# A change to a kernel

A Trainium2 kernel in Tile for eight cores. Each change is traced through the code before it is run; then its result is given, and at the end why.

## The inputs

From the reference program:

~~~python
D_MODEL = 2048
BATCH = 1
SEQ = 256
DEPTH = 1
DIFF_HEADS = 8
DIFF_QK_DIM = 64
DIFF_V_DIM = 2 * DIFF_QK_DIM
DIFF_DIM = DIFF_HEADS * DIFF_V_DIM
Q_BLOCK = 128
RWKV_HEADS = 16
RWKV_HEAD_DIM = 64
RWKV_DIM = RWKV_HEADS * RWKV_HEAD_DIM
DECAY_LORA = 64
AAA_LORA = 64
GATE_LORA = 160
RWKV_IN = 3 * RWKV_DIM + 2 * DECAY_LORA + 2 * AAA_LORA + GATE_LORA
N_MEM = 256
MEM_HEADS = 4
MEM_HEAD_DIM = 256
MEM_DIM = MEM_HEADS * MEM_HEAD_DIM
N_BRANCH = 3
BRANCH_DIM = 1024
D_FF = 5632
CONV_WIDTH = 3
N_IN = 3 * DIFF_DIM + RWKV_IN + MEM_DIM + N_BRANCH * D_MODEL
NORM_EPS = 1e-6
LNX_EPS = 64e-5
kernel_name = "hybrid_diffattn_rwkv7_memxattn_convglu_encoder"
_first_inputs = setup_float32
_narrow_inputs = setup_float32
~~~

The reference program's inputs, by name, type and shape, before any split over the cores:

~~~text
x: bfloat16 [1, 256, 2048]
mem: bfloat16 [1, 256, 2048]
attn_norm_g: bfloat16 [1, 2048]
w_in: bfloat16 [1, 2048, 13728]
diff_qk_g: bfloat16 [1, 2, 2, 64]
diff_lambda: bfloat16 [1, 4, 64]
diff_subln_g: bfloat16 [1, 128]
rwkv_mu: bfloat16 [1, 2, 3488]
rwkv_w0: bfloat16 [1, 2, 1024]
rwkv_w2: bfloat16 [1, 2, 64, 1024]
rwkv_a0: bfloat16 [1, 2, 1024]
rwkv_a2: bfloat16 [1, 2, 64, 1024]
rwkv_g2: bfloat16 [1, 160, 1024]
rwkv_k_k: bfloat16 [1, 1024]
rwkv_k_a: bfloat16 [1, 1024]
rwkv_r_k: bfloat16 [1, 16, 64]
rwkv_lnx_g: bfloat16 [1, 1024]
rwkv_lnx_b: bfloat16 [1, 1024]
mem_norm_g: bfloat16 [1, 2048]
w_mem_kv: bfloat16 [1, 2048, 2048]
mem_qk_g: bfloat16 [1, 2, 256]
w_branch: bfloat16 [1, 3, 1024, 2048]
w_out: bfloat16 [1, 2048, 2048]
ffn_norm_g: bfloat16 [1, 2048]
w_ffn_up: bfloat16 [1, 2048, 11264]
ffn_conv_w: bfloat16 [1, 3, 5632]
ffn_conv_b: bfloat16 [1, 5632]
w_ffn_down: bfloat16 [1, 5632, 2048]
~~~

## The kernel

This version passes the check below. Parts that the changes do not touch are left out, as marked.

~~~python
import numpy as np
import ml_dtypes
from concourse import mybir, bass
BF = mybir.dt.bfloat16
F32 = mybir.dt.float32
AF = mybir.ActivationFunctionType
OP = mybir.AluOpType
AX = mybir.AxisListType
ALL8 = ("core_a", "core_b", "hbm")
GROUPS = [list(range(8))]
DECAY = float(np.exp(-0.5))
def input_shard_spec():
    return {
        "rwkv_w0": (None, None, ALL8),
        "rwkv_w2": (None, None, None, ALL8),
        "rwkv_a0": (None, None, ALL8),
        "rwkv_a2": (None, None, None, ALL8),
        "rwkv_g2": (None, None, ALL8),
        "rwkv_k_k": (None, ALL8),
        "rwkv_k_a": (None, ALL8),
        "rwkv_r_k": (None, ALL8, None),
        "rwkv_lnx_g": (None, ALL8),
# ... lines 23 to 29 left out
def _consts():
# ... lines 31 to 51 left out
    cols["ma16"] = cols["ma"] * np.tile(b16, (1, 2))
# ... lines 53 to 55 left out
    cols["scan"] = np.tile(np.concatenate([(tt % 64 != 0), (tt % 64 != 63)])[None], (128, 1)).astype(float)
# ... lines 57 to 62 left out
def kernel(tc, ins, outs):
# ... lines 64 to 76 left out
    ENG = mybir.EngineType
    es = contextlib.ExitStack()
    with es:
# ... lines 80 to 82 left out
        def w4(shape, name, dt=BF):
            return wp.tile(shape, dt, tag="w4", bufs=11, name=name)
        def w8(shape, name, dt=BF):
            return wp.tile(shape, dt, tag="w8", bufs=9, name=name)
        def T(shape, name, dt=BF):
            return kp.tile(shape, dt, name=name)
        def E1(shape, name, dt=BF):
            return kp.tile(shape, dt, tag="e1", bufs=7, name=name)
        def E2(shape, name, dt=BF):
            return kp.tile(shape, dt, tag="e2", bufs=6, name=name)
        def scr(shape, name, dt=F32, bufs=4):
            return kp.tile(shape, dt, tag="scr", bufs=bufs, name=name)
        def t8(nm):
            return kp.tile([128, 8, 64], BF, tag="t1", bufs=17, name=nm)
        def ps(tag, shape, name, dt=F32):
            return pp.tile(shape, dt, tag=tag, bufs={"pj": 2, "at": 2, "rw": 4}[tag], name=name)
        def lora_off(pid):
            o = pid * 64 - ((pid + 2) // 8) * 32 - ((pid + 1) // 8) * 64
            return o.with_bounds(min_val=0, max_val=352)
        hist = []
        def wdma(o, i, after=None):
            ins_ = nc.sync.dma_start(out=o, in_=i)
            if after is not None:
                tc.add_manual_dep(
# ... lines 107 to 111 left out
            if len(hist) >= 3:
                tc.add_manual_dep(
# ... lines 114 to 119 left out
        def wsplit(o, i, n=2):
            k = o.shape[1]
            st = k // n
            for q in range(n):
                wdma(o[:, q * st : (q + 1) * st], i[:, q * st : (q + 1) * st])
        V, S, G, TE = nc.vector, nc.scalar, nc.gpsimd, nc.tensor
# ... lines 126 to 128 left out
        def C(n, lo=0, hi=None):
            o, w = coff[n]
            return cb[:, o + lo : o + (w if hi is None else hi)]
# ... lines 132 to 154 left out
        cnt = {"A": 8, "B": 0, "C": 0}
        def prow(name, grp, srcs, eng=None):
            t_ = {"A": rA, "B": rB, "C": rC}[grp]
            pcol[name] = (grp, cnt[grp])
            for src in srcs:
                n_, w_ = src.shape
                (eng or G).dma_start(out=t_[cnt[grp] : cnt[grp] + n_, 0:w_], in_=src)
                cnt[grp] += n_
        wl = w4([128, 16, 64], "w_lora")
        wdma(wl[:], win[:, :, bass.ds(lora_off(pid_s) + 6144, 64)])
        wr = {}
        def wload(nm, src, w=128):
            wr[nm] = (w4 if w == 128 else w8)([128, 16, w], "w_" + nm)
            wsplit(wr[nm], src)
        def wcol(c0):
            return win[:, :, bass.ds(pid_s * 128 + c0, 128)]
# ... lines 171 to 198 left out
        def PCV(a_, i):
            o_ = (2 + 5 * a_ + i if i < 5 else 17 + a_) if a_ < 3 else 20 + i
            return pfC[:, o_ : o_ + 1]
# ... lines 202 to 228 left out
        ident = C("ident")
        I32 = mybir.dt.int32
        def newton(ss, n, scale, eps, nm, tok=None):
            v = T([128, n], nm + "_v", F32)
            y_ = T([128, n], nm + "_y", F32)
            t_ = T([128, n], nm + "_t", F32)
            if tok is None:
                V.tensor_scalar(v[:], ss, scale, eps, op0=OP.mult, op1=OP.add if eps > 1e-20 else OP.max)
            else:
                V.scalar_tensor_tensor(v[:], ss, scale, tok[0], op0=OP.mult, op1=OP.mult)
                V.tensor_scalar(v[:], v[:], eps, None, op0=OP.add)
            V.tensor_scalar(
# ... lines 241 to 243 left out
            for _ in range(2):
                V.tensor_tensor(t_[:], y_[:], y_[:], op=OP.mult)
                V.scalar_tensor_tensor(t_[:], t_[:], -0.5, v[:], op0=OP.mult, op1=OP.mult)
                V.scalar_tensor_tensor(y_[:], t_[:], 1.5, y_[:], op0=OP.add, op1=OP.mult)
            if tok is not None:
                V.tensor_tensor(y_[:], y_[:], tok[1], op=OP.mult)
            return y_
        def rowsum(po_, sq, nh):
            o_, _ = coff["bones"]
            r_ = C("ones", 0, 1) if nh == 1 else cb[:, o_ : o_ + 128 : 64]
            TE.matmul(po_, sq, r_, start=True, stop=True)
        def bcast(po_, col):
            TE.matmul(po_, col.broadcast_to([128, 128]), identf[:], start=True, stop=True)
        def bcast_heads(po_, cols, nm):
            ex = T([128, 4, 64], nm + "_ex", F32)
            V.tensor_copy(ex[:], cols.unsqueeze(2).broadcast_to([128, 4, 64]))
            for i in range(2):
                TE.matmul(
                    po_[:, 128 * i : 128 * i + 128], ex[:, 2 * i : 2 * i + 2, :].rearrange("p a b -> p (a b)"),
                    identf[:], start=True, stop=True,
                )
        def bc2(ap):
            return ap.unsqueeze(1).broadcast_to([128, 2, 256])
        def proj(po, w, c0, n, act_t):
            for kt in range(16):
                TE.matmul(po, w[:, kt, c0 : c0 + n], act_t[:, kt, :], start=kt == 0, stop=kt == 15)
        def send(cc, sem, dst, src, pat="R p f -> S p R f"):
            inc = cc.remote_dma_broadcast_einops(dst, src, remote_sem=sem, repeat=pat)
            cc.wait_inc(sem, inc, acquire=[dst])
# ... lines 273 to 292 left out
        xpt = []
        for kg in range(4):
            pt = ps("rw", [128, 4, 256], "xpt", BF)
            xpt.append(pt)
            for j in range(4):
                kt = 4 * kg + j
                for i in range(2):
                    TE.transpose(pt[:, j, 128 * i : 128 * i + 128], xt[i][:, 128 * kt : 128 * kt + 128], ident)
            V.tensor_tensor(
                xg[:, 4 * kg : 4 * kg + 4, :], pt[:],
                ga_f[:, 4 * kg : 4 * kg + 4].unsqueeze(2).broadcast_to([128, 4, 256]), op=OP.mult,
            )
        xs2 = T([128, 2], "xs2", F32)
# ... lines 306 to 311 left out
        xraw = w4([128, 16, 128], "xraw")
        def xraw_part(kg):
            act(xraw[:, 4 * kg : 4 * kg + 4, :], xpt[kg][:, :, bass.ds(half_a * 128, 128)], AF.Copy)
        for kg in range(2):
            xraw_part(kg)
        po = ps("pj", [128, 256], "po_l")
        proj(po[0:64, :], wl, 0, 64, xg)
        prA = ps("at", [128, 16], "prA", BF)
# ... lines 320 to 328 left out
        def PF(n, i=0, w=1):
            grp, o = pcol[n]
            return {"A": pfA, "B": pfB, "C": pfC}[grp][:, o + i : o + i + w]
        V.tensor_copy(rb_x[:], pbc[:])
        muc = T([128, 4], "muc", F32)
        V.tensor_tensor(muc[:], pfA[:, 0:4], pfA[:, 4:8], op=OP.add)
        V.tensor_scalar(muc[:], muc[:], -1.0, 1.0, op0=OP.mult, op1=OP.add)
        def mixa(po, n, c0_, bi):
            pb = pbuf[bi]
            V.tensor_tensor(pb[0:n, 1:257], po, rb_x[0:n, :], op=OP.mult)
            t_ = scr([128, 256], "mixt")
            act(t_[0:n], pb[0:n, 1:257], AF.Copy, scale=c0_)
            return pb, t_
        def mixb(dst, pbt, n, m0_, m1_):
            pb, t_ = pbt
            V.scalar_tensor_tensor(t_[0:n], pb[0:n, 0:256], m0_, t_[0:n], op0=OP.mult, op1=OP.add)
            V.scalar_tensor_tensor(dst, pb[0:n, 2:258], m1_, t_[0:n], op0=OP.mult, op1=OP.add)
        def mix(dst, po, n, m0_, m1_, c0_, bi):
            mixb(dst, mixa(po, n, c0_, bi), n, m0_, m1_)
        lmine = T([64, 256], "lmine")
        mix(lmine[:], po[0:64, :], 64, pfA[0:64, 0:1], pfA[0:64, 4:5], muc[0:64, 0:1], 0)
        (s_,) = c0.sems
        send(c0, s_, gl[:], lmine[:])
        col0.__exit__(None, None, None)
        kah = T([128, 1], "kah", F32)
        V.tensor_scalar(kah[:], PF("ka"), -1.0, 1.0, op0=OP.mult, op1=OP.add)
        w0h = T([128, 4], "w0h", F32)
        V.tensor_scalar(w0h[:], PF("w0", 0, 4), 0.5, None, op0=OP.mult)
        rsx2 = T([128, 2], "rsx2", F32)
        V.tensor_tensor(rsx2[:], rs_x[:], rs_x[:], op=OP.mult)
        half = pid_v % 2
        rsq_x = T([128, 2], "rsq_x", F32)
        V.tensor_copy(rsq_x[:, 0:1], rs_x[:, bass.ds(half, 1)])
        V.tensor_copy(rsq_x[:, 1:2], rsx2[:, bass.ds(half, 1)])
        xq2 = w8([128, 2, 16, 128], "xq2")
        xq, xql = xq2[:, 0], xq2[:, 1]
        for kg in range(2, 4):
            xraw_part(kg)
        sd = C("dist").rearrange("p (a b) -> p a b", a=2)
        nlam = T([128, 1], "nlam", F32)
        lsum = T([128, 2], "lsum", F32)
        def lam1():
            lpr = T([128, 2, 64], "lpr", F32)
            l4 = lamt[:].rearrange("p (a b c) -> p a b c", a=2, b=2)
            V.tensor_tensor(lpr[:], l4[:, :, 0, :], l4[:, :, 1, :], op=OP.mult)
            V.reduce_sum(lsum[:], lpr[:], axis=AX.X)
        def lam2():
            act(lsum[:], lsum[:], AF.Exp)
        def lam3():
            V.tensor_tensor(nlam[:], lsum[:, 1:2], lsum[:, 0:1], op=OP.subtract)
            V.tensor_scalar(nlam[:], nlam[:], -0.2, None, op0=OP.add)
            V.tensor_scalar(C("dist"), C("dist"), slope[:], None, op0=OP.mult)
        def lo4(dst, raw, g_, hi):
            lt = kp.tile([128, 4, 128], F32, tag="lt", bufs=1, name="lt")
            G.tensor_tensor(lt[:], raw, g_.unsqueeze(2).broadcast_to([128, 4, 128]), op=OP.mult)
            G.tensor_tensor(dst, lt[:], hi, op=OP.subtract)
        def xqs():
            for kg in range(4):
                s4 = slice(4 * kg, 4 * kg + 4)
                lo4(xql[:, s4, :], xraw[:, s4, :], ga_b[:, s4], xq[:, s4, :])
        pok = ps("pj", [128, 256], "po_k")
        proj(pok[:], wr["k"], 0, 128, xg)
        mk_ = mixa(pok[:], 128, muc[:, 2:3], 1)
        V.tensor_copy(xq, xg[:, :, bass.ds(half * 128, 128)])
        kT = T([128, 256], "t_k")
        mixb(kT[:], mk_, 128, pfA[:, 2:3], pfA[:, 6:7])
        kkr = T([128, 256], "kkr")
        V.tensor_scalar(kkr[:], kT[:], PF("kk"), None, op0=OP.mult)
        ksq = scr([128, 256], "ksq", BF)
        act(ksq[:], kkr[:], AF.Square)
        por = ps("pj", [128, 256], "po_r")
        proj(por[:], wr["r"], 0, 128, xg)
        mr_ = mixa(por[:], 128, muc[:, 1:2], 0)
        pk = ps("at", [128, 2, 2], "pk")
        for i in range(2):
            rowsum(pk[:, i, :], ksq[:, 128 * i : 128 * i + 128], 2)
        pov = ps("pj", [128, 256], "po_v")
        def vproj(h_):
            for kt in range(8 * h_, 8 * h_ + 8):
                TE.matmul(pov[:], wr["v"][:, kt, :], xg[:, kt, :], start=kt == 0, stop=kt == 15)
        vproj(0)
        rT = T([128, 256], "t_r")
        mixb(rT[:], mr_, 128, pfA[:, 1:2], pfA[:, 5:6])
        H, L = [], []
        tok = {}
        st_ = {"pj": 0, "t": 31.0}
        LAT = {0: 0.0, 1: 1.0, 2: 1.7, 3: 2.8, 6: 5.0, 8: 5.0}
        AVAIL = {"w_dq": 32.5, "w_dk": 35.5, "w_mt": 37.0, "w_mk": 40.5, "w_mv": 43.5, "w_mq": 46.5, "w_dv": 49.5, "wg0": 53.0, "wg2": 56.0, "wg1": 59.0}
        def ready(pre):
            return all((tok.get(p, 1e9) if p not in AVAIL else AVAIL[p]) <= st_["t"] for p in pre)
        def HP(f, pre=(), opens=False, done=None, grp=None, dur=1.05):
            H.append((f, pre, opens, done, grp, dur))
        def LC(*steps):
            L.append([list(steps), 0.0])
        def F(n=1, dt=0.9):
            st_["t"] += dt
            for _ in range(n):
                held = set()
                for i, (f, pre, opens, done, grp, dur) in enumerate(H):
                    if grp not in held and ready(pre) and not (opens and st_["pj"] >= 2):
                        H.pop(i)
                        st_["pj"] += 1 if opens else 0
                        f()
                        st_["t"] += dur
                        if done:
                            tok[done] = st_["t"]
                        break
                    if grp is not None:
                        held.add(grp)
                ran = 0
                for c in L:
                    if ran < 2 and c[0] and c[1] <= st_["t"] and ready(c[0][0][1]):
                        f, pre, done, wait = c[0].pop(0)
                        f()
                        c[1] = st_["t"] + LAT[wait]
                        if done:
                            tok[done] = c[1]
                        ran += 1
        def left():
            return bool(H) or any(c[0] for c in L)
        def mm_pieces(name, shape, mms, step, pre=(), dur=1.05, pres=None):
            for a in range(0, len(mms), step):
                def run(a=a):
                    if a == 0:
                        st_[name] = ps("pj", shape, name)
                    for i in range(a, min(a + step, len(mms))):
                        o_, l_, r_, st, sp = mms[i]
                        TE.matmul(o_(st_[name]), l_, r_, start=st, stop=sp)
                HP(run, pre + ((pres(a),) if pres else ()), a == 0, name if a + step >= len(mms) else None, name, dur)
        def closes(f):
            def g():
                f()
                st_["pj"] -= 1
            return g
        mg_ = w4([128, 16, 128], "mg")
        lo = w4([128, 16, 128], "lo")
        raw = w4([128, 16, 128], "raw")
        mss = T([128, 4], "mss", F32)
        def mtr(kg):
            pt = ps("at", [128, 8, 128], "mpt", BF)
            for j in range(8):
                kt = 8 * kg + j
                TE.transpose(pt[:, j, :], mt[:, 128 * kt : 128 * kt + 128], ident)
            act(raw[:, 8 * kg : 8 * kg + 8, :], pt[:], AF.Copy)
        def mhi(kg):
            s4 = slice(4 * kg, 4 * kg + 4)
            V.tensor_tensor(
                mg_[:, s4, :], raw[:, s4, :], gm_b[:, s4].unsqueeze(2).broadcast_to([128, 4, 128]), op=OP.mult
            )
            lo4(lo[:, s4, :], raw[:, s4, :], gm_b[:, s4], mg_[:, s4, :])
        xqs()
        tok["xq"] = 46.0
        LC((lam1, (), None, 2), (lam2, (), None, 2), (lam3, (), "lam", 1))
        wg, wb, wo_l = {}, {}, []
        def late_loads():
            for n in (0, 2, 1):
                wg[n] = w8([128, 16, 256], f"wg{n}")
                wsplit(wg[n], win[:, :, bass.ds(pid_s * 256 + 7584 + 2048 * n, 256)])
            for n in (0, 2, 1):
                wb[n] = w4([128, 8, 256], f"wb{n}")
                wdma(wb[n][:], ins["w_branch"][0, n].rearrange("(k p) n -> p k n", p=128))
            wo_l.append(w8([128, 16, 256], "wo"))
            wsplit(wo_l[0], ins["w_out"][0].rearrange("(k p) n -> p k n", p=128))
            wdma(xres[:], x0[:, bass.ds(pid_s * 256, 256)].rearrange("(t p) d -> p t d", p=128))
        og, mgt, kv, box = [], [], [], {}
        def open1():
            kv.append(w8([128, 8, 2, 128], "kng", F32))
            kv.append(w4([128, 8, 256], "vg"))
            og[:] = [w4([128, 8, 256], f"og{n}") for n in range(3)]
            box["col1"] = tc.collective(
                replica_groups=GROUPS, shared_outs=[og[0][:], og[1][:], og[2][:], kv[0][:], kv[1][:]], sems=5
            )
            box["c1"] = box["col1"].__enter__()
        def msq(q):
            sq = scr([128, 512], "msq", BF)
            act(sq[:], mt[:, 512 * q : 512 * q + 512], AF.Square, accum_out=mss[:, q : q + 1])
        def k0():
            ms2 = T([128, 1], "ms2", F32)
            V.reduce_sum(ms2[:], mss[:], axis=AX.X)
            st_["rs_m"] = newton(ms2[:], 1, 1.0 / 2048, 1e-6, "rsm")
            r2 = T([128, 1], "rsm2", F32)
            V.tensor_tensor(r2[:], st_["rs_m"][:], st_["rs_m"][:], op=OP.mult)
            st_["rsm2"] = r2
        LC(*[(lambda q=q: msq(q), ("mtr1",), None, 1) for q in range(4)], (k0, (), "k0", 2))
        mm_pieces("pqk", [128, 2, 256], [
            ((lambda po, a_=a_: po[:, a_, :]), wr[nm][:, kt, :], xg[:, kt, :], kt == 0, kt == 15)
            for a_, nm in enumerate(("dq", "dk")) for kt in range(16)], 8, pres=lambda a: ("w_dq", "w_dk")[a // 16])
        LC((lambda: late_loads(), ("mhi3",), None, 1))
        for kg in range(2):
            HP(lambda kg=kg: mtr(kg), ("w_mt",), done=f"mtr{kg}", dur=0.6)
        LC(*[(lambda kg=kg: mhi(kg), (f"mtr{kg // 2}", "prb"), f"mhi{kg}", 1) for kg in range(4)], (lambda: None, (), None, 6), (lambda: None, (), "mlo", 1))
        dqf = T([128, 3, 256], "dqf", F32)
        dqz, dkn = dqf[:, 0:2, :], dqf[:, 2, :]
        G.memset(dqz, 0.0)
        def d1():
            pqk = st_["pqk"]
            dsq = scr([128, 2, 256], "dsq", BF)
            act(dsq[:], pqk[:], AF.Square)
            for m in range(2):
                s = slice(64 * m, 64 * m + 64)
                act(dqz[s, m, :], pqk[s, 0, :], AF.Copy, scale=gq8[s])
            st_["dsq"] = dsq
        gq8 = T([128, 1], "gq8", F32)
        sub8 = T([128, 1], "sub8", F32)
        mqf = T([128, 4], "mqf", F32)
        gfh = T([128, 2], "gfh", F32)
        def d2():
            pss = ps("at", [128, 4, 2], "pss")
            for a_ in range(2):
                for i in range(2):
                    rowsum(pss[:, 2 * a_ + i, :], st_["dsq"][:, a_, 128 * i : 128 * i + 128], 2)
            tk = T([128, 2, 8], "dtok", F32)
            for i, src in enumerate((rsx2, rs_x)):
                V.tensor_copy(
                    tk[:, i, :].rearrange("p (a i m) -> p a i m", a=2, i=2),
                    src[:].unsqueeze(1).unsqueeze(3).broadcast_to([128, 2, 2, 2]),
                )
            st_["drs"] = newton(pss[:].rearrange("p a b -> p (a b)"), 8, 1.0 / 64, 1e-6, "drs", (tk[:, 0, :], tk[:, 1, :]))
        def d3():
            pdk = ps("at", [128, 256], "pdk")
            bcast_heads(pdk, st_["drs"][:, 4:8], "drs")
            tk_ = scr([128, 256], "dktmp")
            act(tk_[:], st_["pqk"][:, 1, :], AF.Copy, scale=PF("dqk", 1))
            V.tensor_tensor(dkn, tk_[:], pdk[:], op=OP.mult)
        LC((d1, ("pqk", "prb"), None, 1), (d2, (), None, 3), (closes(d3), (), "dqk", 2))
        mm_pieces("pmv", [128, 256], [
            ((lambda po: po[:]), mg_[:, kt, :], wr["mv"][:, kt, :], kt == 0, kt == 15) for kt in range(16)], 8, ("mhi3", "w_mv"))
        mvl = T([128, 256], "mvl")
        def mv1():
            act(mvl[:], st_["pmv"][:], AF.Copy, scale=st_["rs_m"][:])
            send(box["c1"], box["c1"].sems[4], kv[1][:], mvl[:])
        LC((closes(mv1), ("pmv", "k0", "open1"), "mv", 6))
        mm_pieces("pmk", [128, 2, 128], [
            ((lambda po, fh=fh: po[:, fh, :]), wr["mk"][:, kt, 128 * fh : 128 * fh + 128], (mg_, lo)[q][:, kt, :],
             q == 0 and kt == 0, q == 1 and kt == 15)
            for fh in range(2) for q in range(2) for kt in range(16)], 16, ("mhi3", "w_mk"), pres=lambda a: "mlo" if a // 16 % 2 else "mhi3")
        def k1():
            sq = scr([128, 2, 128], "mksq", BF)
            act(sq[:], st_["pmk"][:], AF.Square)
            tk_ = scr([128, 2, 128], "mktmp")
            for fh in range(2):
                act(tk_[:, fh, :], st_["pmk"][:, fh, :], AF.Copy, scale=mqf[:, 2 + fh : 3 + fh])
            st_["mksq"], st_["mkt"] = sq, tk_
        def k2():
            pmr = ps("at", [128, 1], "pmr")
            for fh in range(2):
                TE.matmul(pmr[:], st_["mksq"][:, fh, :], C("ones", 0, 1), start=fh == 0, stop=fh == 1)
            st_["mrk"] = newton(pmr[:], 1, 1.0 / 256, 1e-6, "mrk", (st_["rsm2"][:], st_["rs_m"][:]))
        knl = T([128, 2, 128], "knl", F32)
        def k3():
            pmb = ps("at", [128, 128], "pmb")
            bcast(pmb[:], st_["mrk"][:])
            V.tensor_tensor(knl[:], st_["mkt"][:], pmb[:].unsqueeze(1).broadcast_to([128, 2, 128]), op=OP.mult)
            send(box["c1"], box["c1"].sems[3], kv[0][:].rearrange("p r a t -> p r (a t)"), knl[:].rearrange("p a t -> p (a t)"))
        LC((closes(k1), ("pmk", "k0"), None, 1), (k2, (), None, 3), (k3, ("open1",), "mk", 6))
        LC((lambda: open1(), ("mhi3",), "open1", 0))
        mm_pieces("pmq", [128, 2, 128], [
            ((lambda po, fh=fh: po[:, fh, :]), wr["mq"][:, kt, 128 * fh : 128 * fh + 128], (xq, xql)[q][:, kt, :],
             q == 0 and kt == 0, q == 1 and kt == 15)
            for fh in range(2) for q in range(2) for kt in range(16)], 16, ("xq", "w_mq"))
        mqn = T([128, 2, 128], "mqn", F32)
        def q1():
            sq = scr([128, 2, 128], "mqsq", BF)
            act(sq[:], st_["pmq"][:], AF.Square)
            for fh in range(2):
                act(mqn[:, fh, :], st_["pmq"][:, fh, :], AF.Copy, scale=mqf[:, fh : fh + 1])
            st_["mqsq"] = sq
        def q2():
            pmr = ps("at", [128, 1], "pmr2")
            for fh in range(2):
                TE.matmul(pmr[:], st_["mqsq"][:, fh, :], C("ones", 0, 1), start=fh == 0, stop=fh == 1)
            st_["mrq"] = newton(pmr[:], 1, 1.0 / 256, 1e-6, "mrq", (rsq_x[:, 1:2], rsq_x[:, 0:1]))
        LC((closes(q1), ("pmq",), None, 1), (q2, (), "mq", 3))
        mm_pieces("pvv", [128, 2, 128], [
            ((lambda po, i=i: po[:, i, :]), xg[:, kt, 128 * i : 128 * i + 128], wr["dv"][:, kt, :], kt == 0, kt == 15)
            for i in range(2) for kt in range(16)], 16, ("w_dv",))
        dv = T([128, 2, 128], "dv")
        def dv1():
            for i in range(2):
                act(dv[:, i, :], st_["pvv"][:, i, :], AF.Copy, scale=rs_x[:, i : i + 1])
        LC((closes(dv1), ("pvv",), "dv", 1))
        aT = E1([128, 2, 256], "aT")
        def da1(qt):
            p_ = ps("at", [128, 2, 256], "pss2")
            for m in range(2):
                TE.matmul(p_[:, m, :], dqz[:, m, 128 * qt : 128 * qt + 128], dkn, start=True, stop=True)
            st_["pss2"] = p_
# ... lines 616 to 629 left out
        def da3(qt):
            e_, mx = st_["de"], st_["dmx"]
            V.reciprocal(mx[:, 4:6], mx[:, 2:4])
            V.tensor_tensor(mx[:, 5:6], mx[:, 5:6], nlam[:], op=OP.mult)
            V.tensor_scalar(e_[:, 0, :], e_[:, 0, :], mx[:, 4:5], None, op0=OP.mult)
            at_ = kp.tile([128, 256], BF, tag="ap", bufs=2, name=f"at_{qt}")
            V.scalar_tensor_tensor(at_[:], e_[:, 1, :], mx[:, 5:6], e_[:, 0, :], op0=OP.mult, op1=OP.add)
            st_["at"] = at_
        def da4(qt):
            pT = ps("at", [128, 2, 128], "paT", BF)
            for kt in range(2):
                TE.transpose(pT[:, kt, :], st_["at"][:, 128 * kt : 128 * kt + 128], ident)
            act(aT[:, :, 128 * qt : 128 * qt + 128], pT[:], AF.Copy)
        def da5():
            pod = ps("at", [128, 256], "pod")
            for kt in range(2):
                TE.matmul(pod[:], dv[:, kt, :], aT[:, kt, :], start=kt == 0, stop=kt == 1)
            osq = scr([128, 256], "osq", BF)
            act(osq[:], pod[:], AF.Square)
            od = scr([128, 256], "od")
            act(od[:], pod[:], AF.Copy, scale=sub8[:])
            st_["od"], st_["osq"] = od, osq
        def da6():
            pos = ps("at", [128, 2], "pos")
            for i in range(2):
                rowsum(pos[:, i : i + 1], st_["osq"][:, 128 * i : 128 * i + 128], 1)
            st_["orr"] = newton(pos[:], 2, 1.0 / 128, 1e-6, "orr")
        o_df = T([128, 256], "o_df")
        def da7():
            ors = ps("at", [128, 256], "ors")
            for i in range(2):
                bcast(ors[:, 128 * i : 128 * i + 128], st_["orr"][:, i : i + 1])
            V.tensor_tensor(o_df[:], st_["od"][:], ors[:], op=OP.mult)
            send(box["c1"], box["c1"].sems[0], og[0][:], o_df[:])
        LC(*[(lambda f=f, qt=qt: f(qt), ("dqk", "lam"), None, w) for qt in range(2) for f, w in ((da1, 1), (da2, 3), (da3, 2), (da4, 1))],
           (da5, ("dv",), None, 1), (da6, (), None, 3), (da7, ("open1",), "og0", 8))
        pair_t = (pid_t // 2) * 2
# ... lines 667 to 678 left out
            st_["me"], st_["mmx"] = e_, mx
        def ma2():
            mx = st_["mmx"]
            V.reciprocal(mx[:, 2:3], mx[:, 1:2])
            pr_ = kp.tile([128, 256], BF, tag="ap", bufs=2, name="mpr")
            V.tensor_scalar(pr_[:], st_["me"][:], mx[:, 2:3], None, op0=OP.mult)
            st_["mpr"] = pr_
        pair_a = (pid_a // 2) * 2
        mv = T([128, 2, 256], "mv")
        def ma3():
            act(mv[:], kv[1][:, bass.ds(pair_a, 2), :], AF.Copy)
            pT = ps("at", [128, 2, 128], "pmT", BF)
            for kt in range(2):
                TE.transpose(pT[:, kt, :], st_["mpr"][:, 128 * kt : 128 * kt + 128], ident)
            mT = T([128, 2, 128], "mT")
            act(mT[:], pT[:], AF.Copy)
            st_["mT"] = mT
        def ma4():
            pom = ps("at", [128, 2, 128], "pom")
            for fh in range(2):
                for kt in range(2):
                    TE.matmul(pom[:, fh, :], mv[:, kt, 128 * fh : 128 * fh + 128], st_["mT"][:, kt, :], start=kt == 0, stop=kt == 1)
            o_mm = T([128, 256], "o_mm")
            act(o_mm[:], pom[:].rearrange("p a b -> p (a b)"), AF.Copy)
            send(box["c1"], box["c1"].sems[2], og[2][:], o_mm[:])
        LC((ma1, ("mk", "mq"), None, 3), (ma2, (), None, 2), (ma3, ("mv",), None, 1), (ma4, (), "og2", 8))
        tgt = T([128, 3, 2, 256], "tgt")
        def gate_e(n, j):
            z_ = scr([128, 256], "zg")
            V.tensor_tensor(z_[:], st_[f"pg{n}{j}"][:], rb_x[:], op=OP.mult)
            act(tgt[:, n, j, :], z_[:], AF.Tanh, scale=0.5)
        for n in (0, 2):
            for j in range(2):
                for a in range(2):
                    def run(n=n, j=j, a=a):
                        if a == 0:
                            st_[f"pg{n}{j}"] = ps("pj", [128, 256], "pgate")
                        for kt in range(8 * a, 8 * a + 8):
                            TE.matmul(st_[f"pg{n}{j}"][:], wg[n][:, kt, 128 * j : 128 * j + 128], xg[:, kt, :], start=kt == 0, stop=kt == 15)
                    HP(run, (f"wg{n}",), a == 0, f"pg{n}{j}" if a else None, f"pg{n}{j}")
                LC((closes(lambda n=n, j=j: gate_e(n, j)), (f"pg{n}{j}",), f"tg{n}{j}", 1))
        def gate1_mm(th, j):
            sl = slice(128 * th, 128 * th + 128)
            if j == 0:
                st_[f"pg1{th}"] = ps("pj", [128, 2, 128], "pgate1")
            for kt in range(16):
                TE.matmul(st_[f"pg1{th}"][:, j, :], wg[1][:, kt, 128 * j : 128 * j + 128], xg[:, kt, sl], start=kt == 0, stop=kt == 15)
        def gate1_e(th):
            sl = slice(128 * th, 128 * th + 128)
            z_ = scr([128, 2, 128], "zg1")
            V.tensor_tensor(z_[:], st_[f"pg1{th}"][:], rb_x[:, sl].unsqueeze(1).broadcast_to([128, 2, 128]), op=OP.mult)
            act(tgt[:, 1, :, sl], z_[:], AF.Tanh, scale=0.5)
        for j in range(2):
            HP(lambda j=j: gate1_mm(0, j), ("wg1",), j == 0, "pg10" if j else None, "pg10")
        LC((closes(lambda: gate1_e(0)), ("pg10",), "tg10", 1))
        msum = E2([128, 2, 256], "msum", F32)
        def branch(n, th, first):
            sl = slice(128 * th, 128 * th + 128)
            pb2 = ps("pj", [128, 2, 128], "pbr")
            for j in range(2):
                for k_ in range(8):
                    if n == 2:
                        r_ = og[2][:].rearrange("p r (a t) -> p r a t", a=2)[:, 2 * (k_ // 2) + th, k_ % 2, :]
                    else:
                        r_ = og[n][:, k_, sl]
                    TE.matmul(pb2[:, j, :], wb[n][:, k_, 128 * j : 128 * j + 128], r_, start=k_ == 0, stop=k_ == 7)
            if first:
                V.scalar_tensor_tensor(msum[:, :, sl], tgt[:, n, :, sl], 1.0, pb2[:], op0=OP.add, op1=OP.mult)
            else:
                t_ = scr([128, 2, 128], "gt")
                V.scalar_tensor_tensor(t_[:], tgt[:, n, :, sl], 1.0, pb2[:], op0=OP.add, op1=OP.mult)
                V.tensor_tensor(msum[:, :, sl], msum[:, :, sl], t_[:], op=OP.add)
        for n in (0, 2):
            HP(lambda n=n: branch(n, 0, n == 0), (f"og{n}", f"tg{n}0", f"tg{n}1"))
        def prb():
            prB = ps("at", [128, 32], "prB", BF)
            TE.transpose(prB[:, 0:nB], rB[0:nB, :], cb[0:nB, 0:nB])
            V.tensor_copy(pfB[:, 0:nB], prB[:, 0:nB])
            V.tensor_copy(gm_b[:], PF("gm", 0, 16))
            V.tensor_scalar(gq8[:], PF("dqk"), 0.125, None, op0=OP.mult)
            V.tensor_scalar(sub8[:], PF("sub"), 0.8, None, op0=OP.mult)
            V.tensor_scalar(mqf[:, 0:2], PF("mqk", 0, 2), 1.0 / 16, None, op0=OP.mult)
            V.tensor_copy(mqf[:, 2:4], PF("mqk", 2, 2))
        def prc():
            prC = ps("at", [128, 32], "prC", BF)
            TE.transpose(prC[:], rC[:], cb[0:32, 0:32])
            V.tensor_copy(pfC[:], prC[:])
            V.tensor_scalar(gfh[:], PF("gf", 0, 2), 0.5, None, op0=OP.mult)
        LC((prc, ("mq",), None, 1))
        L.insert(0, L.pop())
        LC((prb, (), "prb", 1))
        L.insert(0, L.pop())
        krs = newton(pk[:].rearrange("p a b -> p (a b)"), 4, 1.0, 1e-24, "krs")
        tw = T([64, 2, 256], "tw")
        act(tw[:], gl[:, 0:2, :], AF.Tanh)
        th1 = E2([128, 2, 256], "th1", F32)
        ta = E1([128, 2, 256], "ta")
        pz = ps("at", [128, 2, 256], "pz")
        for d in range(2):
            TE.matmul(pz[:, d, :], wls[:, d, :], tw[:, d, :], start=True, stop=True)
        pa = ps("at", [128, 2, 256], "pa")
        for d in range(2):
            TE.matmul(pa[:, d, :], wls[:, 2 + d, :], gl[:, 2 + d, :], start=True, stop=True)
        vproj(1)
        pkb = ps("rw", [128, 256], "pkb")
        bcast_heads(pkb, krs[:], "krs")
        for d in range(2):
            act(th1[:, d, :], pz[:, d, :], AF.Tanh, scale=0.5, bias=w0h[:, d : d + 1])
        for d in range(2):
            act(ta[:, d, :], pa[:, d, :], AF.Tanh, scale=0.5, bias=w0h[:, 2 + d : 3 + d])
        Lc = E2([128, 2, 256], "Lc", F32)
        scn = C("scan")
        V.tensor_scalar(th1[:, 0, :], th1[:, 0, :], 1.0, None, op0=OP.add)
        V.tensor_tensor_scan(Lc[:, 0, :], scn[:, 0:256], th1[:, 0, :], 0.0, op0=OP.mult, op1=OP.add)
        V.tensor_scalar(th1[:, 1, :], th1[:, 1, :], 1.0, None, op0=OP.add)
        V.tensor_tensor_scan(
            Lc[:, 1, :][:, ::-1], scn[:, 256:512][:, ::-1], th1[:, 1, :][:, ::-1], 0.0, op0=OP.mult, op1=OP.add
        )
        kkn = T([128, 256], "kkn")
        V.tensor_tensor(kkn[:], kkr[:], pkb[:], op=OP.mult)
        Pi = E1([128, 2, 256], "Pi")
        iP = E1([128, 2, 256], "iP")
        for d in range(2):
            act(iP[:, d, :], Lc[:, d, :], AF.Exp, scale=DECAY / 2)
            act(Pi[:, d, :], Lc[:, d, :], AF.Exp, scale=-DECAY / 2)
        V.tensor_scalar(ta[:], ta[:], 0.5, 0.5, op0=OP.mult, op1=OP.add)
        kdir = E1([128, 2, 256], "kdir")
        V.tensor_scalar(kdir[:], ta[:], PF("ka"), kah[:], op0=OP.mult, op1=OP.add)
        V.tensor_tensor(ta[:], ta[:], bc2(kkn[:]), op=OP.mult)
        def fl2(t):
            return t[:].rearrange("p a b -> p (a b)")
        BE, KA = t8("BE"), t8("KA")
        V.tensor_tensor(fl2(BE), fl2(ta), fl2(iP), op=OP.mult)
        AR = E2([128, 8, 2, 64], "AR")
        kk4 = kkn[:].rearrange("p (n t) -> p n t", t=64)
        for d in range(2):
            e_ = slice(0, 1) if d == 0 else slice(63, 64)
            act(AR[:, 4 * d : 4 * d + 4, 0, e_], kk4[:, :, e_], AF.Copy)
        for d in range(2):
            a_, pv_ = AR[:, 4 * d : 4 * d + 4, 0, :], Pi[:, d, :].rearrange("p (n t) -> p n t", t=64)
            lo_, hi_ = slice(0, 63), slice(1, 64)
            V.tensor_tensor(
                a_[:, :, hi_ if d == 0 else lo_], pv_[:, :, lo_ if d == 0 else hi_], kk4[:, :, hi_ if d == 0 else lo_], op=OP.mult
            )
            V.tensor_tensor(AR[:, 4 * d : 4 * d + 4, 1, :], pv_, rT[:].rearrange("p (n t) -> p n t", t=64), op=OP.mult)
        mv_ = mixa(pov[:], 128, muc[:, 3:4], 1)
        vT = T([128, 256], "t_v")
        mixb(vT[:], mv_, 128, pfA[:, 3:4], pfA[:, 7:8])
        F(4)
        def smm(dst, lf, rf, extra=None, plist=range(8)):
            for p in plist:
                for h in range(2):
                    s = slice(64 * h, 64 * h + 64)
                    TE.matmul(dst(p)[s], lf(p)[s], rf(p)[s], start=True, stop=extra is None)
                    if extra is not None:
                        lf2, rf2 = extra
                        TE.matmul(dst(p)[s], lf2(p)[s], rf2(p)[s], start=False, stop=True)
        def tr64(dst, src, plist=range(8)):
            for p in plist:
                for h in range(2):
                    s = slice(64 * h, 64 * h + 64)
                    TE.transpose(dst(p)[s], src(p)[s], cb[s, coff["ident"][0] + 64 * h : coff["ident"][0] + 64 * h + 64])
        def b8(n):
            return C(n).unsqueeze(1).broadcast_to([128, 8, 64])
        mg = C("mg")
        ma = C("ma")
        NM = E2([128, 8, 128], "NM")
        KM = E2([128, 8, 128], "KM")
        def gram_mm(L_, d):
            pg = ps("rw", [128, 4, 128], "pg")
            smm(lambda p: pg[:, p - 4 * d, :], lambda p: L_[:, p, :],
                lambda p: AR[:, p, :, :].rearrange("q a b -> q (a b)"), plist=range(4 * d, 4 * d + 4))
            return pg
        def gram_ev(dst, d, pg):
            V.tensor_tensor(
                dst[:, 4 * d : 4 * d + 4, :], pg[:],
                mg[:, 128 * d : 128 * d + 128].unsqueeze(1).broadcast_to([128, 4, 128]), op=OP.mult,
            )
        An = t8("An")
        N0, A0, L1, L1T, L2T = t8("N0"), t8("A0"), t8("L1"), t8("L1T"), t8("L2T")
        X, TX = t8("X0"), t8("TX0")
        def msk(n, d):
            return C(n)[:, 64 * d : 64 * d + 64].unsqueeze(1).broadcast_to([128, 4, 64])
# ... lines 862 to 868 left out
        N_ = NM[:, :, 0:64]
        def early1():
            for d in range(2):
                V.tensor_tensor(An[:, 4 * d : 4 * d + 4, :], pA[:, 4 * d : 4 * d + 4, :], msk("ma", d), op=OP.mult)
            V.tensor_tensor(TX[:], b8("i64"), A0[:], op=OP.subtract)
            V.tensor_tensor(X[:], b8("i64"), N0[:], op=OP.subtract)
        def early2():
            for d in range(2):
                gram_ev(NM, d, pgs[d])
        def kam():
            V.tensor_tensor(kdir[:], kdir[:], bc2(kT[:]), op=OP.mult)
            V.tensor_tensor(fl2(KA), fl2(kdir), fl2(iP), op=OP.mult)
            G.tensor_copy(PC[:, 0:4], Piv[:, 0, :, 63])
            G.tensor_copy(PC[:, 4:8], Piv[:, 1, :, 0])
        PC = T([128, 8], "PC", F32)
        Piv = Pi[:].rearrange("q d (n t) -> q d n t", t=64)
        def sq_mm(nc_, ac_):
            pn = ps("rw", [128, 8, 64], "pn")
            smm(lambda p: pn[:, p, :], lambda p: ac_[:, p, :], lambda p: nc_[:, p, :])
            pa_ = ps("rw", [128, 8, 64], "pa_")
            smm(lambda p: pa_[:, p, :], lambda p: nc_[:, p, :], lambda p: ac_[:, p, :])
            return pn, pa_
        def sq_ev(pn, pa_, lv):
            N2, A2 = t8(f"N2_{lv}"), t8(f"A2_{lv}")
            V.tensor_copy(N2[:], pn[:])
            act(A2[:], pa_[:], AF.Copy)
            return N2, A2
# ... lines 896 to 903 left out
        tokV = T([128, 4, 64], "tokV")
        tg = T([64, 3, 256], "tg")
        def toks1():
            pt1 = ps("rw", [128, 2, 8, 64], "pt1", BF)
            tr64(lambda p: pt1[:, 0, p, :], lambda p: AR[:, p, 0, :])
            tr64(lambda p: pt1[:, 1, p, :], lambda p: BE[:, p, :])
            act(tokA[:, :, 0, :], pt1[:, 0], AF.Copy)
            act(tokB[:], pt1[:, 1], AF.Copy)
        def toks2():
            pt2 = ps("rw", [128, 12, 64], "pt2", BF)
            tr64(lambda p: pt2[:, p, :], lambda p: KA[:, p, :])
            tr64(lambda p: pt2[:, 8 + p, :], lambda p: vT[:, 64 * p : 64 * p + 64], plist=range(4))
            act(tokV[:], pt2[:, 8:12, :], AF.Copy)
            act(tg[:], gl[:, 4:7, :], AF.Tanh, scale=0.5)
            act(tokK[:], pt2[:, 0:8, :], AF.Copy)
        def toks3():
            pmv = ps("rw", [128, 8, 64], "pmv")
            smm(lambda p: pmv[:, p, :], lambda p: KM[:, p, 0:64], lambda p: tokV[:, p % 4, :])
            act(tokA[:, :, 1, :], pmv[:], AF.Copy)
        def gramk():
            pgs = [gram_mm(KA, d) for d in range(2)]
            for d in range(2):
                gram_ev(KM, d, pgs[d])
        def masks():
            V.tensor_tensor(L1T[:], An[:], b8("b32"), op=OP.mult)
            V.tensor_tensor(L1[:], N_, b8("b32"), op=OP.mult)
            V.tensor_tensor(L2T[:], An[:], b8("b64"), op=OP.mult)
        for lv in range(3):
# ... lines 932 to 942 left out
            X, TX = Xn, TXn
# ... lines 944 to 950 left out
        py = ps("rw", [128, 8, 64], "py")
# ... lines 952 to 966 left out
        X, TX = Xn, TXn
# ... lines 968 to 977 left out
        R = t8("R")
        V.tensor_tensor(R[:], X[:], pz3[:], op=OP.subtract)
        F(2)
        QR = E2([128, 8, 2, 64], "QR")
# ... lines 982 to 992 left out
        XM = t8("XM")
# ... lines 994 to 996 left out
            extra=(lambda p: tokK[:, p, :], lambda p: tokV[:, p % 4, :]))
        Psi = E2([128, 8, 64], "Psi", F32)
        V.tensor_tensor(Psi[:], pS[:], PC[:].unsqueeze(2).broadcast_to([128, 8, 64]), op=OP.mult)
        ST = t8("ST")
        V.tensor_copy(ST[:, 1, :], Psi[:, 0, :])
        V.tensor_copy(ST[:, 6, :], Psi[:, 7, :])
        prt = ps("rw", [128, 8, 64], "prt")
        smm(lambda p: prt[:, p, :], lambda p: QR[:, p, 0, :], lambda p: NM[:, p, 64:128])
        RT_ = t8("RT_")
        def hop(st):
            pst = ps("rw", [128, 2, 64], "pst")
            for d, (p, nx) in enumerate(((st + 1, st + 2), (6 - st, 5 - st))):
                smm(lambda p_: pst[:, d, :], lambda p_: XM[:, p, :], lambda p_: ST[:, p, :], plist=(p,))
                V.scalar_tensor_tensor(
                    ST[:, nx, :], pst[:, d, :], PC[:, p : p + 1], Psi[:, p, :], op0=OP.mult, op1=OP.add
                )
        pY = ps("rw", [128, 4, 64], "pY")
        for h in range(2):
            s = slice(64 * h, 64 * h + 64)
            TE.matmul(pY[s].rearrange("p a b -> p (a b)"), zer[s], kkn[s], start=True, stop=False)
        hop(0)
        V.tensor_tensor(RT_[:], prt[:], AR[:, :, 1, :], op=OP.add)
        for n in range(4):
            for h in range(2):
                s = slice(64 * h, 64 * h + 64)
                for d in range(2):
                    p = 4 * d + n
                    TE.matmul(pY[s, n, :], QR[s, p, 1, :], NM[s, p, 64:128], start=False, stop=False)
                    TE.matmul(pY[s, n, :], tokV[s, n, :], KM[s, p, 64:128], start=False, stop=False)
        def yadd(p, stop):
            for h in range(2):
                s = slice(64 * h, 64 * h + 64)
                TE.matmul(pY[s, p % 4, :], ST[s, p, :], RT_[s, p, :], start=False, stop=stop)
        hop(1)
        for p in (1, 6, 2, 5):
            yadd(p, False)
        F(1)
        yadd(3, False)
        yadd(4, True)
        yb = T([128, 256], "yb")
        V.tensor_copy(yb[:], pY[:].rearrange("p a b -> p (a b)"))
        rkp = scr([128, 256], "rkp", BF)
        V.scalar_tensor_tensor(rkp[:], rT[:], PF("rk"), kT[:], op0=OP.mult, op1=OP.mult)
        pm = ps("rw", [128, 256], "pm")
        TE.matmul(pm[:], C("cent"), yb[:], start=True, stop=True)
        ysq = scr([128, 256], "ysq", BF)
        act(ysq[:], pm[:], AF.Square)
        pb_ = ps("rw", [128, 256], "pb_")
        TE.matmul(pb_[:], C("bones"), rkp[:], start=True, stop=True)
        pv = ps("rw", [128, 2, 2], "pv")
        for i in range(2):
            rowsum(pv[:, i, :], ysq[:, 128 * i : 128 * i + 128], 2)
        yc = E1([128, 256], "yc", F32)
        act(yc[:], pm[:], AF.Copy, scale=PF("lg"))
        yr = newton(pv[:].rearrange("p a b -> p (a b)"), 4, 1.0 / 64, 64e-5, "yr")
        V.tensor_scalar(tg[:], tg[:], 0.5, 0.5, op0=OP.mult, op1=OP.add)
        pgg = ps("rw", [128, 256], "pgg")
        for i in range(3):
            TE.matmul(pgg[:], wls[:, 4 + i, :], tg[:, i, :], start=i == 0, stop=i == 2)
        gg = E1([128, 256], "gg", F32)
        act(gg[:], pgg[:], AF.Copy)
        F(1)
        yrs = ps("rw", [128, 256], "yrs")
        bcast_heads(yrs, yr[:], "yr")
        bon = E1([128, 256], "bon", F32)
        V.tensor_tensor(bon[:], pb_[:], vT[:], op=OP.mult)
        V.tensor_scalar(bon[:], bon[:], PF("lb"), None, op0=OP.add)
        V.tensor_tensor(yc[:], yc[:], yrs[:], op=OP.mult)
        V.tensor_tensor(yc[:], yc[:], bon[:], op=OP.add)
        o_rw = T([128, 256], "o_rw")
        V.tensor_tensor(o_rw[:], yc[:], gg[:], op=OP.mult)
        send(box["c1"], box["c1"].sems[1], og[1][:], o_rw[:])
        while left():
            F(1)
        c1, col1 = box["c1"], box["col1"]
        col1.__exit__(None, None, None)
        h2g = w8([128, 2, 8, 2, 128], "h2g")
        sg = T([128, 8, 2], "sg", F32)
        mgt[:] = [w4([128, 8, 2, 128], f"mgt{i}") for i in range(2)]
        col2 = tc.collective(
            replica_groups=GROUPS, shared_outs=[mgt[0][:], mgt[1][:], h2g[:, 0], h2g[:, 1], sg[:]], sems=5
        )
        c2 = col2.__enter__()
        mbh = T([128, 2, 2, 128], "mbh")
        for th in range(2):
            sl = slice(128 * th, 128 * th + 128)
            if th == 1:
                for j in range(2):
                    gate1_mm(1, j)
                gate1_e(1)
                branch(0, 1, True)
                branch(2, 1, False)
            pb2 = ps("pj", [128, 2, 128], "pbr1")
            for j in range(2):
                for k_ in range(8):
                    TE.matmul(pb2[:, j, :], wb[1][:, k_, 128 * j : 128 * j + 128], og[1][:, k_, sl], start=k_ == 0, stop=k_ == 7)
            t_ = scr([128, 2, 128], "gt1")
            V.scalar_tensor_tensor(t_[:], tgt[:, 1, :, sl], 1.0, pb2[:], op0=OP.add, op1=OP.mult)
            V.tensor_tensor(mbh[:, th], msum[:, :, sl], t_[:], op=OP.add)
            send(c2, c2.sems[3 + th], mgt[th][:].rearrange("p r a t -> p r (a t)"), mbh[:, th].rearrange("p a t -> p (a t)"))
        FT = [(0, 128), (128, 128), (256, 128), (384, 128), (512, 128), (640, 64)]
        wu = []
        for q in range(6):
            nk = 3 if q < 5 else 1
            w_ = (w8 if q < 5 else w4)([128, nk, 2, 640], f"wu{q}")
            for a_ in range(2):
                wdma(w_[:, :, a_, :], wup[:, 3 * q : 3 * q + nk, bass.ds(pid_s * 704 + 5632 * a_, 640)])
            wu.append(w_)
        x2 = E1([128, 2, 256], "x2")
        x2s = E1([128, 2, 256], "x2s")
        h2h = T([128, 2, 2, 128], "h2h")
        pssq = ps("rw", [128, 2], "pssq")
        for th in range(2):
            sl = slice(128 * th, 128 * th + 128)
            pw = ps("at", [128, 2, 128], "pwo")
            for j in range(2):
                TE.matmul(pw[:, j, :], xres[:, th, 128 * j : 128 * j + 128], C("ident2"), start=True, stop=False)
                for kt in range(16):
                    TE.matmul(pw[:, j, :], wo_l[0][:, kt, 128 * j : 128 * j + 128], mgt[th][:, kt // 2, kt % 2, :], start=False, stop=kt == 15)
            act(h2h[:, th, 0, :], pw[:, 0, :], AF.Copy, scale=gfh[:, 0:1])
            last_h2 = V.tensor_scalar(h2h[:, th, 1, :], pw[:, 1, :], gfh[:, 1:2], None, op0=OP.mult)
            send(c2, c2.sems[th], h2g[:, th].rearrange("p r a t -> p r (a t)"), h2h[:, th].rearrange("p a t -> p (a t)"))
            V.tensor_scalar(x2[:, :, sl], pw[:], 0.5, None, op0=OP.mult)
            act(x2s[:, :, sl], pw[:], AF.Square, scale=0.5)
        wrem = w4([128, 16, 2, 64], "wrem")
        for a_ in range(2):
            wdma(wrem[:, :, a_, :], wup[:, :, bass.ds(pid_s * 704 + 5632 * a_ + 640, 64)], last_h2)
        wd = []
        dview = ins["w_ffn_down"][0].rearrange("(r f) n -> f r n", r=8)
        for (f0, n_) in FT:
            w_ = w4([128, 8, 256], "wd")
            wdma(w_[0:n_], dview[f0 : f0 + n_])
            wd.append(w_)
        ag = []
        for q in range(3):
            w_ = w8([128, 2, 8, 256], f"ag{q}")
            ag += [w_[:, 0], w_[:, 1]]
        ofg = [w4([128, 8, 256], f"ofg{i}") for i in range(2)]
        pus = {}
        def up_mm(i, th=None):
            f0, n_ = FT[i]
            if i not in pus:
                pus[i] = ps(("pj", "at")[i % 2], [128, 2, 256], "pu")
            pu = pus[i]
            for a_ in range(2 if i < 5 else 1):
                for kt in range(16):
                    l_ = wu[kt // 3][:, kt % 3, a_, f0 : f0 + 128] if i < 5 else wrem[:, kt].rearrange("p a f -> p (a f)")
                    if th is None:
                        TE.matmul(pu[:, a_, :], l_, h2g[:, :, kt // 2, kt % 2, :], start=kt == 0, stop=kt == 15)
                    else:
                        TE.matmul(pu[:, a_, 128 * th : 128 * th + 128], l_, h2g[:, th, kt // 2, kt % 2, :], start=kt == 0, stop=kt == 15)
        def ssq():
            for th in range(2):
                for j in range(2):
                    TE.matmul(pssq[:, th : th + 1], x2s[:, j, 128 * th : 128 * th + 128], C("ones", 0, 1), start=j == 0, stop=j == 1)
            V.tensor_copy(scol[:], pssq[:])
            send(c2, c2.sems[2], sg[:], scol[:])
            col2.__exit__(None, None, None)
# ... lines 1155 to 1164 left out
        def rb2_make():
            s2t = T([128, 2], "s2t", F32)
            V.reduce_sum(s2t[:], sg[:].rearrange("p r t -> p t r"), axis=AX.X)
            rs2 = newton(s2t[:], 2, 1.0 / 2048, 1e-6, "rs2")
            pr2 = ps("rw", [128, 256], "pr2")
            for i in range(2):
                bcast(pr2[:, 128 * i : 128 * i + 128], rs2[:, i : i + 1])
            V.tensor_copy(rb2[:], pr2[:])
        def up_ev(i):
# ... lines 1174 to 1186 left out
            ac = kp.tile([128, 256], BF, tag="ac", bufs=3, name=f"ac{i}")
# ... lines 1188 to 1197 left out
        def down(i, t_):
            n_ = FT[i][1]
            for r_ in range(8):
                TE.matmul(pd[t_][:], ag[i][0:n_, r_, 128 * t_ : 128 * t_ + 128], wd[i][0:n_, r_, :], start=False, stop=i == 5 and r_ == 7)
# ... lines 1202 to 1221 left out
~~~

## The check

Each version is built for the chip and then run in the instruction-level simulator with its race detector on. The run must end, and the outputs must be finite and agree with the reference within bounds. A version can fail by a data race, a semaphore race, a deadlock, NaN or inf, wrong values, a read of memory that it has not written, or a refusal by the build. The simulator fills memory that was never written with NaN and refuses most reads of bytes that still belong to an earlier tile. Tile gives a tile its slot at its first write; tiles of one tag take their slots in the order in which the code first writes them, while other ready work may be reordered; a deadlock over slots is found when the kernel is built. The race detector takes semaphore waits and drains, with what follows from them, as order. Queue order serves between TensorE's matmuls and transposes, except in the row-tile case below; on another engine it does not order a compute instruction's write after an earlier compute instruction's read, whatever the distance. It also counts as data races, when nothing orders them, two engines on one PSUM bank and 32-partition quadrant, reads included; two matmuls from different row tiles of one tiling mode into one bank and quadrant; and two Pool instructions in which different Q7 cores both read or both write the same 16 partitions, the cores being counted from each operand's start partition. A wait on an engine's compute instruction covers its earlier compute instructions. Most reads of SBUF or PSUM bytes last written under another tensor's name are refused, padding included.

## Change 1, to the kernel above

~~~diff
--- before.py
+++ after.py
@@ -411,7 +411,7 @@
         mixb(rT[:], mr_, 128, pfA[:, 1:2], pfA[:, 5:6])
         H, L = [], []
         tok = {}
-        st_ = {"pj": 0, "t": 31.0}
+        st_ = {"pj": 0, "t": 36.0}
         LAT = {0: 0.0, 1: 1.0, 2: 1.7, 3: 2.8, 6: 5.0, 8: 5.0}
         AVAIL = {"w_dq": 32.5, "w_dk": 35.5, "w_mt": 37.0, "w_mk": 40.5, "w_mv": 43.5, "w_mq": 46.5, "w_dv": 49.5, "wg0": 53.0, "wg2": 56.0, "wg1": 59.0}
         def ready(pre):
@@ -420,8 +420,9 @@
             H.append((f, pre, opens, done, grp, dur))
         def LC(*steps):
             L.append([list(steps), 0.0])
-        def F(n=1, dt=0.9):
+        def F(n=1, dt=0.5):
             st_["t"] += dt
+            t0 = st_["t"]
             for _ in range(n):
                 held = set()
                 for i, (f, pre, opens, done, grp, dur) in enumerate(H):
@@ -444,6 +445,7 @@
                         if done:
                             tok[done] = c[1]
                         ran += 1
+            st_["t"] = max(st_["t"], t0 + 0.7)
         def left():
             return bool(H) or any(c[0] for c in L)
         def mm_pieces(name, shape, mms, step, pre=(), dur=1.05, pres=None):
@@ -477,8 +479,7 @@
             )
             lo4(lo[:, s4, :], raw[:, s4, :], gm_b[:, s4], mg_[:, s4, :])
         xqs()
-        tok["xq"] = 46.0
-        LC((lam1, (), None, 2), (lam2, (), None, 2), (lam3, (), "lam", 1))
+        tok["xq"] = 34.0
         wg, wb, wo_l = {}, {}, []
         def late_loads():
             for n in (0, 2, 1):
@@ -510,13 +511,13 @@
             V.tensor_tensor(r2[:], st_["rs_m"][:], st_["rs_m"][:], op=OP.mult)
             st_["rsm2"] = r2
         LC(*[(lambda q=q: msq(q), ("mtr1",), None, 1) for q in range(4)], (k0, (), "k0", 2))
+        for kg in range(2):
+            HP(lambda kg=kg: mtr(kg), ("w_mt",), done=f"mtr{kg}", dur=0.6)
+        LC(*[(lambda kg=kg: mhi(kg), (f"mtr{kg // 2}", "prb"), f"mhi{kg}", 1) for kg in range(4)], (lambda: None, (), None, 6), (lambda: None, (), "mlo", 1))
         mm_pieces("pqk", [128, 2, 256], [
             ((lambda po, a_=a_: po[:, a_, :]), wr[nm][:, kt, :], xg[:, kt, :], kt == 0, kt == 15)
             for a_, nm in enumerate(("dq", "dk")) for kt in range(16)], 8, pres=lambda a: ("w_dq", "w_dk")[a // 16])
         LC((lambda: late_loads(), ("mhi3",), None, 1))
-        for kg in range(2):
-            HP(lambda kg=kg: mtr(kg), ("w_mt",), done=f"mtr{kg}", dur=0.6)
-        LC(*[(lambda kg=kg: mhi(kg), (f"mtr{kg // 2}", "prb"), f"mhi{kg}", 1) for kg in range(4)], (lambda: None, (), None, 6), (lambda: None, (), "mlo", 1))
         dqf = T([128, 3, 256], "dqf", F32)
         dqz, dkn = dqf[:, 0:2, :], dqf[:, 2, :]
         G.memset(dqz, 0.0)
@@ -530,6 +531,7 @@
             st_["dsq"] = dsq
         gq8 = T([128, 1], "gq8", F32)
         sub8 = T([128, 1], "sub8", F32)
+        LC((lam1, (), None, 2), (lam2, (), None, 2), (lam3, (), "lam", 1))
         mqf = T([128, 4], "mqf", F32)
         gfh = T([128, 2], "gfh", F32)
         def d2():
@@ -749,7 +751,7 @@
                 V.scalar_tensor_tensor(t_[:], tgt[:, n, :, sl], 1.0, pb2[:], op0=OP.add, op1=OP.mult)
                 V.tensor_tensor(msum[:, :, sl], msum[:, :, sl], t_[:], op=OP.add)
         for n in (0, 2):
-            HP(lambda n=n: branch(n, 0, n == 0), (f"og{n}", f"tg{n}0", f"tg{n}1"))
+            HP(lambda n=n: branch(n, 0, n == 0), (f"og{n}", f"tg{n}0", f"tg{n}1"), grp="br")
         def prb():
             prB = ps("at", [128, 32], "prB", BF)
             TE.transpose(prB[:, 0:nB], rB[0:nB, :], cb[0:nB, 0:nB])
@@ -1067,7 +1069,7 @@
         V.tensor_tensor(o_rw[:], yc[:], gg[:], op=OP.mult)
         send(box["c1"], box["c1"].sems[1], og[1][:], o_rw[:])
         while left():
-            F(1)
+            F(1, 0.1)
         c1, col1 = box["c1"], box["col1"]
         col1.__exit__(None, None, None)
         h2g = w8([128, 2, 8, 2, 128], "h2g")
~~~

### Trace

1. The diff in order.
 - `st_["t"]` starts at 36.0, not 31.0. It is a Python number used only at build.
 - `F` adds 0.5 per call, saves `t0`, and raises `t` to at least `t0 + 0.7` at the end.
 - `tok["xq"]` goes from 46.0 to 34.0, gating "pmq".
 - The lam chain in `L` moves behind `late_loads` and ahead of `d1`. It touches `lsum`, `nlam` and `C("dist")`.
 - `mtr` and `mhi` enter `H` and `L` before "pqk" and `late_loads`. They touch tag "at", `raw`, `mg_`, `lo`, `lt`.
 - The branch pieces get `grp="br"` (`msum`, tag "pj").
 - The last loop calls `F(1, 0.1)`.
 No shape, index, semaphore or operand changes; only emission order does.

2. First trips, `F(4)`; `L` begins prb, prc, msq, mhi, late_loads, lam. t = 36.5.
 - Trip 1: `mtr0` needs w_mt = 37.0, so it is skipped with grp None. The first pqk piece needs 32.5 and runs: t = 37.55, pj = 1. `prb` runs (tok 38.55), then lam1.
 - Trip 2: `mtr0`, t = 38.15. `mhi0` needs "prb" at 38.55 and stays.
 - Trip 3: `mtr1`, t = 38.75; then msq0 and mhi0.
 - Trip 4: the second pqk piece, t = 39.8; then msq1 and mhi1.
 `gm_b` is copied in `prb` before `mhi0` reads it, and `raw` is written by `mtr0` first. mhi2 and mhi3 wait for "mtr1".

3. Can a step now run before its producer? `q1` lists only "pmq" yet reads `mqf`, `prb`'s output. pmq needs `w_mq` = 46.5, while `prb` went in trip 1. With 46.5 still in AVAIL, lowering "xq" from 46.0 admits nothing earlier; `xqs()` is also emitted above it. `k1` uses `mqf[:, 2 + fh...]`, behind mhi3, hence behind prb. `gfh` is written in `prc`, behind "mq", and `left()` empties `L` before `h2h` reads it.

4. Does lam still precede its use? Every da1 to da4 step carries `("dqk", "lam")`, and `"lam"` is set only when lam3 has been emitted. `nlam` and the scaled `C("dist")` therefore exist in code order (da2 is partly left out). Closed by that tuple.

5. Can `send(box["c1"], ..., o_rw[:])` meet an unset key? `open1` needs "mhi3". Printed `F` calls give 4 + 2 + 1 + 1 trips; other calls may stand in omitted lines. On printed trips alone, mhi3 would come in trip 6 with token 43.4, trip 7 spends its two runs on k0 and the empty step, and trip 8 on late_loads and lam2, leaving `open1` out. The old code on those trips is later still: from 31.9 nothing in `H` is ready in the first `F(4)` until 32.5, so it never reached mhi3, yet it passed. The omitted lines must therefore hold further `F` calls, and the new order reaches mhi3 in fewer trips. Their exact count is left out; no failure follows.

6. Could `msum` be added to before it is set? Branch 2 accumulates, and branch 0 writes with `first`. If branch 0 is not ready, `held.add(grp)` holds "br", so branch 2 is passed over. The new group closes it.

7. Can the last loop spin? Each `F(1, 0.1)` advances t by at least 0.8. Every token named is in AVAIL, set by a step or, for "xq", assigned directly. pj = 2 cannot stall for good: pqk closes by d3, pmv by mv1 (k0, open1), pmk by k1 (mlo), pmq by q1, pvv by dv1, the gates by `gate_e` and `gate1_e`, and none needs another open. `mtr` opens nothing.

8. Slots.
 - "at" (2): only `pss2` is seen living across steps; others are evacuated in their own step (ma1 is partly left out).
 - "pj" (2): an uncounted branch tile waits for a holder, and no holder depends on a branch.
 - w4 (11): `raw`, `mg_`, `lo` are first written in the same mutual order. `late_loads` still stands before `open1` in `L`, both on mhi3, so wb then vg/og keep their order. Old holders (dq, dk, mt, raw) are released by matmuls, by `mtr`, `msq` and `mhi`, which read none of wb, vg or og.
 - E2 (6): th1, Lc, AR, NM, KM, QR fill it; Psi and msum reuse th1 and Lc, dead early. If msum comes before QR, QR and Psi take those two.
 - E1: a late `aT` takes a slot such as ta's, dead after BE.

9. scr (4): mksq and mkt live from k1 to k3, mqsq from q1 to q2, od and osq from da5 to da7. Could they jam? Releases in k2, k3, q2, da6, da7 allocate no scr. da5 follows eight waited da steps (about 13 units) after dqk, well past k and q. Two "at" tiles stuck on scr evacuation would be one way; only `pod` is seen to evacuate into scr. No cycle found.

10. Engines and PSUM: no instruction is new, so operand legality is unchanged. Reordered accesses go through Tile tiles, whose waits Tile generates, and two live PSUM tiles never share a bank, as the Trainium skill says for PSUM safety under Tile; transposes and matmuls use separate tiles.

11. Forecast: no fault follows from the printed lines. The riskiest access is the `msum` accumulation under changed timing, closed by `held.add(grp)`; the residual risk is slot order in omitted lines. It should pass.

Verdict before the run: it passes the check (chance of passing: 86 in 100).

### Result

The version passed the check.

## Why change 1 passed

A near version read memory that it had not written, or went out of bounds:

~~~text
concourse.bass_interp.WorkerFailure: Worker process crashed during simulation: 1 (exit code 1), 2 (exit code 1), 3 (exit code 1), 4 (exit code 1), 5 (exit code 1), 8 (exit code 1)
Worker 1 raised RuntimeError: Attempt to read data for sbuf tensor msum_426 (id: 87) accessed memory that's potentially conflicting with
- tokA_686 (line 92, id: 128)
(The other workers' errors are in this exception's `raised`, and on stderr.)
~~~

From that version to this one:

~~~diff
--- before.py
+++ after.py
@@ -752,5 +752,5 @@
                 V.tensor_tensor(msum[:, :, sl], msum[:, :, sl], t_[:], op=OP.add)
         for n in (0, 2):
-            HP(lambda n=n: branch(n, 0, n == 0), (f"og{n}", f"tg{n}0", f"tg{n}1"))
+            HP(lambda n=n: branch(n, 0, n == 0), (f"og{n}", f"tg{n}0", f"tg{n}1"), grp="br")
         def prb():
             prB = ps("at", [128, 32], "prB", BF)
~~~

The weakest place is `msum`. `branch(0, 0, True)` writes `msum[:, :, sl]`; `branch(2, 0, False)` adds to it, reading it first. No slot wait or semaphore can repair emission in the wrong order, because Tile orders what the code emits.

In `F`, an `H` entry may be passed over when its tokens are missing. Branch 0 waits for "og0", behind the long da chain; branch 2 waits for "og2", behind ma1 to ma4. Without a group, branch 2 can be emitted as soon as "og2" and its gates are ready. With `grp="br"`, a skipped branch 0 reaches `held.add(grp)`, and `grp not in held` then blocks branch 2 for that trip. Branch 0 stands first in `H`, so the write always comes first.

The near version differs only in that argument. Its message names a read of `msum_426` that conflicts with `tokA_686`: this is the add's read of `msum`, whose slot still held tokA's bytes because branch 0 had not yet written it. The argument can change the build only by holding branch 2 back in a trip that skips branch 0, so without it branch 2 was emitted first. The rule comes from the code and the message.

The earlier passing kernel also lacked the group; there likely the old clock emitted branch 0 first (its full trip sequence is not printed).

On a chip. No chip run of this version is shown, and a pass in the simulator leaves that open.

The trace in hindsight. Step 6 decided it, and its reason is the real one. Step 5 is false: "trip 7 spends its two runs on k0 and the empty step, and trip 8 on late_loads and lam2". On printed trips, trip 7 stands at t = 42.9, below 43.4, and runs lam2 and d1; `F` then lifts t to 43.6. Trip 8 reaches 45.15 after a pmv piece and runs k0 and the empty step. `open1` is still out, so the conclusion survives; it rests on left-out `F` calls. Step 8's "th1, Lc, AR, NM, KM, QR fill it" likely misses tokA, whose allocation is left out: the near run puts `msum` on bytes that tokA, not th1 or Lc, wrote last. Step 9's list of scr tiles that live across steps omits `dsq`, held from d1 to d2, and its count of "at" tiles that wait on scr omits `pdk`, whose evacuation in d3 reads `tk_` from scr. The pass settles the slot doubts of steps 8 and 9 for this build.

To carry over. When a change retimes a build-time scheduler that skips unready pieces, check for each accumulator that the piece that first writes it cannot be overtaken by one that adds to it, as a shared group enforces here.
